# A change to a kernel

A Trainium2 kernel in Tile. Each change is traced through the code before it is run; then its result is given, and at the end why.

## The inputs

From the reference program:

~~~python
D_MODEL = 1024
BATCH = 1
SEQ = 256
DEPTH = 2
HGRN_HEADS = 8
HGRN_EXPAND = 128
HGRN_VDIM = 128
HGRN_KEY_WIDTH = HGRN_HEADS * HGRN_EXPAND
HGRN_VAL_WIDTH = HGRN_HEADS * HGRN_VDIM
HGRN_SCALE = HGRN_EXPAND ** -0.5
CHUNK = 64
F_MIN = 1e-6
CONV_CH = D_MODEL
CONV_K = 3
D_FF = 2816
N_EXPERTS = 8
TOP_K = 2
EPS = 1e-6
N_DENSE = (DEPTH + 1) // 2
N_MOE = DEPTH // 2
IN_SPLITS = (HGRN_KEY_WIDTH, HGRN_KEY_WIDTH, HGRN_VAL_WIDTH, HGRN_VAL_WIDTH,
             CONV_CH, CONV_CH, CONV_CH, D_MODEL, D_MODEL)
IN_WIDTH = sum(IN_SPLITS)
HEAD_DIM = 64
ROT_DIM = HEAD_DIM // 4
ROPE_THETA = 500000.0
Q_BLOCK = 128
NEG = -1e30
PLE_DIM = 256
DA_HEADS = 4
DA_QK = DA_HEADS * 2 * HEAD_DIM
DA_VDIM = 2 * HEAD_DIM
DA_WIDTH = DA_HEADS * DA_VDIM
DSA_HEADS = 8
DSA_WIDTH = DSA_HEADS * HEAD_DIM
IDX_HEADS = 8
IDX_DIM = 64
DSA_TOPK_MAX = 256
NSA_GROUPS = 2
NSA_HPG = 4
NSA_HEADS = NSA_GROUPS * NSA_HPG
NSA_WIDTH = NSA_HEADS * HEAD_DIM
KV_C = NSA_GROUPS * HEAD_DIM
CMP_LEN = 32
def setup_inputs(seed=0):
    out = dict(first_inputs(seed))
    for name, value in second_inputs(seed + 1).items():
        if name != "x":
            out[name + "_2"] = value
    return out
def setup_inputs(seed=0):
    import zlib
    import numpy as np
    out = dict(_drawn_inputs(seed))
    spreads = {}
    factors = {'lower_bounds': 4.711,
     'norm_g_2': 3.622,
     'diff_lambda_2': 3.309,
     'diff_subln_g_2': 8.0,
     'cmp_pe_k_2': 8.0,
     'cmp_pe_v_2': 4.64,
     'ple_norm_g_2': 70.36,
     'final_norm_g_2': 22.705}
    for name, (base, spread) in spreads.items():
        noise = np.random.default_rng([zlib.crc32(name.encode()), seed]).standard_normal(out[name].shape)
        drawn = base * np.exp(spread * noise) if base else spread * noise
        out[name] = __import__('jax').numpy.asarray(drawn.astype(out[name].dtype))
    for name, factor in factors.items():
        out[name] = (out[name] * factor).astype(out[name].dtype)
    return out
~~~

## The kernel

This version passes the check below. Parts that the changes do not touch are left out, as marked.

~~~python
import math
from contextlib import ExitStack
import concourse.bass as bass
import concourse.tile as tile
from concourse import mybir
from concourse._compat import with_exitstack
F32 = mybir.dt.float32
F32R = mybir.dt.float32r
BF16 = mybir.dt.bfloat16
I32 = mybir.dt.int32
U32 = mybir.dt.uint32
AF = mybir.ActivationFunctionType
OP = mybir.AluOpType
AX = mybir.AxisListType
P = 128
T = 256
D = 1024
KB = 8
HEADS = 8
FF = 2816
NE = 8
EPS = 1e-6
F_MIN = 1e-6
HSCALE = 128 ** -0.5
NEG = -1e30
class _Op:
    def __init__(self, hi, lo, per):
        self.hi, self.lo, self.per = hi, lo, per
    def _get(self, ts, kb, n):
        t, r = ts[kb // self.per], kb % self.per
        return t[:, r:r + n, :]
    def h(self, kb):
        return self._get(self.hi, kb, 1)[:, 0, :]
    def l(self, kb):
        return self._get(self.lo, kb, 1)[:, 0, :]
    def pair(self, u):
        return [self._get(t, 2 * u, 2).rearrange("p a t -> p (a t)") for t in (self.hi, self.lo)]
class _Squares:
    def __init__(self, k):
        self.k = k
        self.acc = k.act.tile([P, 2, T], F32, tag=k.sqtag, name="sqa", bufs=2)
    def add(self, u, scale=None):
        k, nc = self.k, self.k.nc
        dst = self.acc if u == 0 else k.t512().rearrange("p (a t) -> p a t", a=2)
        for j in range(1 if scale is None else 2):
            s = slice(None) if scale is None else slice(j, j + 1)
            src = k.xT[:, 2 * u:2 * u + 2, :][:, s, :]
            sc = 1.0 if scale is None else scale[:, 2 * u + j:2 * u + j + 1]
            nc.scalar.activation(dst[:, s, :], src, AF.Square, scale=sc)
        if u:
            nc.gpsimd.tensor_add(self.acc, self.acc, dst)
    def mean(self):
        k, nc = self.k, self.k.nc
        ps = k.psa()
        for i in range(2):
            for j in range(2):
                nc.tensor.matmul(ps[:, i * P:(i + 1) * P], self.acc[:, j, i * P:(i + 1) * P], k.ones,
                                 start=j == 0, stop=j == 1)
        ms = k.sml.tile([P, 2], F32, tag="ms", name="ms")
        nc.vector.tensor_scalar(ms, ps[:, 0:T].rearrange("p (i c) -> p i c", i=2)[:, :, 0], 1.0 / D, None, OP.mult)
        return ms
class _Norm:
    def __init__(self, k, col):
        self.k, self.col = k, col
        self.x = k.kop_pair()
        self.sq = _Squares(k)
    def block(self, u):
        k = self.k
        for m in (2 * u, 2 * u + 1):
            k.split(self.x.h(m), self.x.l(m), k.xT[:, m, :], self.col[:, m:m + 1])
        self.sq.add(u)
    def finish(self):
        k = self.k
        self.rt = k.rsqrt(self.sq.mean(), 2)
        self.rb = k.bcast_rows(self.rt, "rb")
        return self
class _Route:
    def __init__(self, k, col, rw):
        self.k, self.col, nc = k, col, k.nc
        self.xw = k.slot(0, name="xw")
        self.hh = k.act.tile([P, 2, D], F32R, tag="s1", name="hh")
        self.hl = k.act.tile([P, 2, D], F32R, tag="s2", name="hl")
        self.rw = k.sml.tile([P, KB, NE], F32, tag="rw", name="rw", bufs=1)
        nc.scalar.dma_start(self.rw, rw.rearrange("(kb p) e -> p kb e", p=P))
        self.lg = k.psa()
        self.sq = _Squares(k)
    def block(self, u):
        k, nc, PE = self.k, self.k.nc, self.k.nc.tensor
        for m in (2 * u, 2 * u + 1):
            nc.scalar.activation(self.xw[:, m, :], k.xT[:, m, :], AF.Copy, scale=self.col[:, m:m + 1])
            PE.matmul(self.lg[0:NE, 0:T], self.rw[:, m, :], self.xw[:, m, :], start=m == 0, stop=m == KB - 1)
        self.sq.add(u)
        ps = k.psa()
        for i in range(2):
# ... lines 95 to 99 left out
    def finish(self):
        self.rt = self.k.rsqrt(self.sq.mean(), 2)
        return self
class _Norm2:
    def __init__(self, k):
        self.k = k
        self.x = k.kop_pair()
        self.wf = k.vcol("final_norm", 0)
        self.sq = [_Squares(k), _Squares(k)]
        for u in range(4):
            for m in (2 * u, 2 * u + 1):
                k.split(self.x.h(m), self.x.l(m), k.xT[:, m, :], k.wfg[:, m:m + 1])
            self.sq[0].add(u)
            self.sq[1].add(u, self.wf)
        if k.stop == "blk1":
            self.finish()
    def finish(self):
        k, nc = self.k, self.k.nc
        V = nc.vector
        ms1, ms2 = self.sq[0].mean(), self.sq[1].mean()
        r1 = k.rsqrt(ms1, 2)
        t = k.sml.tile([P, 2], F32, tag="n2t", name="n2t")
        V.tensor_mul(t, r1, r1)
        V.tensor_mul(t, t, ms2)
        r2 = k.rsqrt(t, 2)
        self.rt = k.sml.tile([P, 2], F32, tag="n2r", name="n2r")
        V.tensor_mul(self.rt, r1, r2)
        self.rb = k.bcast_rows(self.rt, "rb")
        r1b = k.bcast_rows(r1, "rb")
        for m in range(KB):
            V.scalar_tensor_tensor(k.xT[:, m, :], k.xT[:, m, :], self.wf[:, m:m + 1], r1b, OP.mult, OP.mult)
        return self
class _Final:
    def __init__(self, k):
        self.k = k
        self.sq = _Squares(k)
        self.y = [k.act.tile([P, 4, T], F32, tag="t4", name="yf", bufs=5) for _ in range(2)]
        self.col = k.vcol("final_norm_g_2", 0)
    def block(self, u):
        k, nc = self.k, self.k.nc
        for m in (2 * u, 2 * u + 1):
            nc.vector.tensor_scalar(self.y[m // 4][:, m % 4, :], k.xT[:, m, :], self.col[:, m:m + 1], None, OP.mult)
        self.sq.add(u)
    def finish(self):
        k, nc = self.k, self.k.nc
        rt = k.rsqrt(self.sq.mean(), 2)
        for i in range(2):
            for hf in range(2):
                ps = k.psa()
                for j in range(4):
                    nc.tensor.transpose(ps[:, j * P:(j + 1) * P], self.y[hf][:, j, i * P:(i + 1) * P], k.ident)
                t = k.t512()
                k.scaled(t, ps, rt[:, i:i + 1])
                nc.sync.dma_start(k.out[0, i * P:(i + 1) * P, hf * 512:hf * 512 + 512], t)
class _Kernel:
    def __init__(self, ctx, tc, a, out):
        self.ctx, self.tc, self.nc, self.a, self.out = ctx, tc, tc.nc, a, out
        pool = lambda name, bufs, **kw: ctx.enter_context(tc.tile_pool(name=name, bufs=bufs, **kw))
        self.cst = pool("cst", 1)
        self.tmp = pool("tmp", 4)
    def pools(self, ctx, n, raw, wsp, kop, kper, pg, pa):
        self.sqtag = ("xl", "sqa")[n - 1]
        pool = lambda name, bufs, **kw: ctx.enter_context(self.tc.tile_pool(name=f"{name}{n}", bufs=bufs, **kw))
        self.kper = kper
        self.sml = pool("sml", 3)
        self.rawp = pool("rawp", raw)
        self.wsp = pool("wsp", wsp)
        self.kop = pool("kop", kop)
        self.act = pool("act", 1)
        self.pg = pool("pg", pg, space=bass.MemoryType.PSUM)
        self.pa = pool("pa", pa, space=bass.MemoryType.PSUM)
    def kop_pair(self, nkb=KB):
        per = self.kper
        mk = lambda: [self.kop.tile([P, per, T], F32R, tag="kop", name="kop") for _ in range(0, nkb, per)]
        return _Op(mk(), mk(), per)
    def psg(self):
        return self.pg.tile([P, 512], F32, tag="pg", name="pg")
    def psa(self):
        return self.pa.tile([P, 512], F32, tag="pa", name="pa")
    def t512(self):
        return self.tmp.tile([P, 512], F32, tag="t512", name="t512")
    def split(self, hi, lo, src, scale):
        nc = self.nc
        nc.scalar.activation(hi, src, AF.Copy, scale=scale)
        nc.vector.scalar_tensor_tensor(lo, src, scale, hi.bitcast(F32), OP.mult, OP.subtract)
    def split1(self, hi, lo, src):
        nc = self.nc
        nc.scalar.activation(hi, src, AF.Copy)
        nc.vector.tensor_sub(lo, src, hi.bitcast(F32))
    def load(self, src, shape):
        n = math.prod(shape)
        raw = self.rawp.tile([P, 2048], F32, tag="raw", name="raw")
        v = raw[:, :n]
        if len(shape) == 2:
            v = v.rearrange("p (a b) -> p a b", a=shape[0])
        self.nc.sync.dma_start(v, src)
        return v
    def wsplit(self, raw, shape):
        n = math.prod(shape)
        hi = self.wsp.tile([P, 1024], F32R, tag="whi", name="whi")
        lo = self.wsp.tile([P, 1024], F32R, tag="wlo", name="wlo")
        h = hi[:, :n].rearrange("p (a b) -> p a b", a=shape[0])
        l = lo[:, :n].rearrange("p (a b) -> p a b", a=shape[0])
        self.split1(h, l, raw)
        return h, l
    def mm3(self, out, ahi, alo, bhi, blo, start, stop):
        mm = self.nc.tensor.matmul
        mm(out, ahi, bhi, start=start, stop=False)
        mm(out, ahi, blo, start=False, stop=False)
        mm(out, alo, bhi, start=False, stop=stop)
    def gemm_fm(self, w, x, nkb, c0, ncols, evict):
        ucols = 2048 // nkb
        ccols = 1024 // nkb
        bank = None
        m = 0
        for u0 in range(0, ncols, ucols):
            n = min(ucols, ncols - u0)
            raw = self.load(
                w[:, c0 + u0:c0 + u0 + n].rearrange("(kb p) c -> p kb c", p=P), (nkb, n))
            for q0 in range(0, n, ccols):
                whi, wlo = self.wsplit(raw[:, :, q0:q0 + ccols], (nkb, ccols))
                for b in range(ccols // P):
                    if m % 2 == 0:
                        bank = self.psg()
                    o = bank[:, (m % 2) * T:(m % 2) * T + T]
                    for kb in range(nkb):
                        ws = slice(b * P, b * P + P)
                        self.mm3(o, whi[:, kb, ws], wlo[:, kb, ws], x.h(kb), x.l(kb),
                                 kb == 0, kb == nkb - 1)
                    if m % 2:
                        evict(m // 2, bank)
                    m += 1
    def gemm_tm(self, w, x, c0, ncols, evict):
        for u0 in range(0, ncols, 512):
            n = min(512, ncols - u0)
# ... lines 235 to 248 left out
    def bc2(self, rb):
        return rb.unsqueeze(1).to_broadcast([P, 2, T])
    def rsqrt(self, ms, n, tag="rt"):
        nc = self.nc
        e = self.sml.tile([P, n], F32, tag=tag + "e", name="rse")
        nc.vector.tensor_scalar(e, ms, EPS, None, OP.add)
        r = self.sml.tile([P, n], F32, tag=tag, name="rs")
        nc.gpsimd.tensor_tensor(r, e, self.mhalf[:, :n], OP.pow)
        return r
    def bcast_rows(self, rt, tag):
        nc = self.nc
        ps = self.psa()
        for i in range(2):
            nc.tensor.matmul(ps[:, i * P:i * P + P], rt[:, i:i + 1].to_broadcast([P, P]), self.ident,
                             start=True, stop=True)
        rb = self.sml.tile([P, T], F32, tag=tag, name="rb", bufs=2)
        nc.vector.tensor_copy(rb, ps[:, :T])
        return rb
    def setup(self):
        nc, cst, a = self.nc, self.cst, self.a
        g = nc.gpsimd
        def mk(name, shape, dt=F32):
            return cst.tile(shape, dt, tag=name, name=name)
# ... lines 272 to 276 left out
        self.upper = self.act.tile([P, P], F32, tag="upper", name="upper")
        g.affine_select(self.upper, self.ones, pattern=[[1, P]], base=0, channel_multiplier=-1,
                        compare_op=OP.is_gt, fill=0.0)
        self.xT = mk("xT", [P, KB, T])
        self.mhalf = mk("mhalf", [P, 16])
        nc.vector.memset(self.mhalf, -0.5)
        rows1 = self.act.tile([P, P], F32, tag="s1", name="rows1")
# ... lines 284 to 297 left out
        rows2 = self.act.tile([P, P], F32, tag="s2", name="rows2")
# ... lines 299 to 303 left out
        for i, nm in enumerate(("cmp_pe_k_2", "cmp_pe_v_2")):
# ... lines 305 to 307 left out
        ps = self.psa()
# ... lines 309 to 313 left out
        w = self.sml.tile([P, 8], F32, tag="lbm", name="lbm", bufs=1)
        e0 = self.sml.tile([P, 8], F32, tag="lbe0", name="lbe0", bufs=1)
        e1 = self.sml.tile([P, 8], F32, tag="lbe1", name="lbe1", bufs=1)
# ... lines 317 to 332 left out
        xt = self.act.tile([P, 2, D], F32, tag="s0", name="xtok")
# ... lines 334 to 336 left out
        mk1 = lambda name, shape: self.act.tile(shape, F32, tag=name, name=name)
# ... lines 338 to 359 left out
        self.lm["d"] = m
    def vcol(self, name, layer, n=8):
        r = self.col[name] + layer * n
        return self.v1[:, r:r + n]
    def load_x(self, nxt):
        nc = self.nc
        for u in range(4):
            ps = self.psa()
            for j in range(2):
                for i in range(2):
                    nc.tensor.transpose(ps[:, (j * 2 + i) * P:(j * 2 + i + 1) * P],
                                        self.x0[:, i, (2 * u + j) * P:(2 * u + j + 1) * P], self.ident)
            nc.scalar.copy(self.xT[:, 2 * u:2 * u + 2, :].rearrange("p a t -> p (a t)"), ps)
            nxt.block(u)
    def add_x(self, u, ps, nxt):
        xs = self.xT[:, 2 * u:2 * u + 2, :].rearrange("p a t -> p (a t)")
        self.nc.vector.tensor_add(xs, xs, ps)
        nxt.block(u)
    def slot(self, i, shape=(P, KB, T), name=None):
        return self.act.tile(list(shape), F32, tag=f"s{i}", name=name or f"s{i}")
    def mixer(self, layer, nrm, nxt):
        nc, a = self.nc, self.a
        V, A = nc.vector, nc.scalar
# ... lines 383 to 388 left out
        rv = self.sml.tile([P, 2], F32, tag="rv", name="rv")
        V.tensor_scalar(rv, nrm.rt, 0.5 * HSCALE, None, OP.mult)
        rh = self.sml.tile([P, 2], F32, tag="rh", name="rh")
        V.tensor_scalar(rh, nrm.rt, 0.5, None, OP.mult)
        rsq = self.sml.tile([P, T], F32, tag="rsq", name="rsq", bufs=1)
        V.tensor_mul(rsq, nrm.rb, nrm.rb)
        lf, kk, cum, q = (self.slot(i) for i in range(4))
        def ev_f(u, ps):
            V.tensor_tensor(pr(lf, u), f3(ps), rb2, OP.mult)
            A.activation(pr(kk, u), pr(lf, u), AF.Sigmoid, scale=-1.0)
            A.activation(pr(lf, u), pr(lf, u), AF.Sigmoid)
            if layer:
                for h in (2 * u, 2 * u + 1):
                    V.tensor_scalar(lf[:, h, :], lf[:, h, :], self.omlb[:, h:h + 1], self.lb[:, h:h + 1],
                                    OP.mult, OP.add)
                    V.tensor_scalar(kk[:, h, :], kk[:, h, :], self.omlb[:, h:h + 1], None, OP.mult)
            V.tensor_scalar(pr(lf, u), pr(lf, u), F_MIN, None, OP.max)
# ... lines 406 to 410 left out
        def ev_q(u, ps):
            V.tensor_tensor(pr(q, u), f3(ps), rb2, OP.mult)
            t = self.t512()
            A.activation(t, pr(q, u).rearrange("p a t -> p (a t)"), AF.Tanh, scale=0.5)
            V.scalar_tensor_tensor(pr(q, u), f3(t), 1.0, pr(q, u), OP.add, OP.mult)
# ... lines 416 to 418 left out
        def ev_v(c, n, i, ps):
            A.activation(v[:, i, c:c + n], ps, AF.Copy, scale=rv[:, i:i + 1])
        def ev_g(c, n, i, ps):
            t = self.t512()
            A.activation(t, ps, AF.Tanh, scale=rh[:, i:i + 1])
            V.tensor_scalar(g[:, i, c:c + n], ps, nrm.rt[:, i:i + 1], None, OP.mult)
            V.scalar_tensor_tensor(g[:, i, c:c + n], t, 1.0, g[:, i, c:c + n], OP.add, OP.mult)
# ... lines 426 to 429 left out
        vt = self.act.tile([P, KB, T + 2], F32, tag="s5", name="vt")
        V.memset(vt[:, :, 0:2], 0.0)
        cc = self.kop_pair()
        def ev_b(u, ps):
            V.tensor_tensor(vt[:, 2 * u:2 * u + 2, 2:], f3(ps), self.bc2(rsq), OP.mult)
        def ev_u(u, ps):
            s = vt[:, 2 * u:2 * u + 2, 2:]
            V.tensor_tensor(s, f3(ps), s, OP.mult)
# ... lines 438 to 450 left out
        def ev_gate(t):
            def ev(u, ps):
                V.tensor_tensor(pr(t, u), f3(ps), rb2, OP.mult)
                A.activation(pr(t, u), pr(t, u), AF.Tanh, scale=0.5)
            return ev
        def ev_yb(u, ps):
            V.scalar_tensor_tensor(pr(tb, u), pr(tb, u), 1.0, f3(ps), OP.add, OP.mult)
# ... lines 458 to 470 left out
        def ev_ya(u, ps):
            t = pr(ta, u)
            V.scalar_tensor_tensor(t, t, 1.0, f3(ps), OP.add, OP.mult)
            V.tensor_add(t, t, pr(tb, u))
            self.split(*mg.pair(u), t.rearrange("p a t -> p (a t)"), 0.5)
# ... lines 476 to 479 left out
    def hgrn(self, grp, layer, lf, kk, cum, q, v, g, o):
        nc = self.nc
        V, A, PE = nc.vector, nc.scalar, nc.tensor
        hs = slice(2 * grp, 2 * grp + 2)
        tl = lambda nm, bufs=1: self.act.tile([P, 512], F32, tag=nm, name=nm, bufs=bufs)
# ... lines 485 to 499 left out
        et = self.sml.tile([P, 2, 4], F32, tag="het", name="het")
        A.activation(et.rearrange("p h c -> p (h c)").unsqueeze(2), tot, AF.Exp)
        fq = self.sml.tile([P, 2, 2, 2], F32, tag="hfq", name="hfq")
# ... lines 503 to 505 left out
        kx = self.act.tile([P, 2, 2, 64], F32, tag="kx", name="kx")
        qx = self.act.tile([P, 2, 2, 64], F32, tag="qx", name="qx")
        V.tensor_tensor(kx, hc(ke)[:, :, 0:2, :], fq[:, :, 0, :].unsqueeze(3).to_broadcast([P, 2, 2, 64]), OP.mult)
        V.tensor_tensor(qx, hc(qe)[:, :, 2:4, :], fq[:, :, 1, :].unsqueeze(3).to_broadcast([P, 2, 2, 64]), OP.mult)
        s = self.act.tile([P, 4, P], F32, tag="hs", name="hs")
        b4 = lambda t: t.rearrange("p (a t) -> p a t", a=4)
        def level(h, l, r):
            ps = self.psa()
            for i in range(4):
                PE.matmul(ps[:, i * P:i * P + P], b4(l)[:, i, :], b4(r)[:, i, :], start=True, stop=True)
            mk = self.lm[h].unsqueeze(1).to_broadcast([P, 4, P])
            if h == 32:
                V.tensor_tensor(s, b4(ps), mk, OP.mult)
            else:
                V.copy_predicated(s, mk.bitcast(U32), b4(ps))
# ... lines 521 to 540 left out
        ps = self.psa()
# ... lines 542 to 544 left out
        s2 = self.act.tile([P, 2, P], F32, tag="hs2", name="hs2")
        ps = self.psa()
# ... lines 547 to 556 left out
        sq = self.t512()
        A.activation(sq, po, AF.Square)
        ss = self.sml.tile([P, 4], F32, tag="hss", name="hss")
# ... lines 560 to 572 left out
    def dense(self, j, nrm, nxt):
        nc, a = self.nc, self.a
        V, A = nc.vector, nc.scalar
        nrm.finish()
        rb2 = self.bc2(nrm.rb)
        rhb = self.sml.tile([P, T], F32, tag="rsq", name="rhb", bufs=1)
# ... lines 579 to 581 left out
        ghi = [self.act.tile([P, KB, T], F32R, tag=f"s{i}", name=f"ghi{i}") for i in range(3)]
        glo = [self.act.tile([P, KB, T], F32R, tag=f"s{i + 3}", name=f"glo{i}") for i in range(3)]
# ... lines 584 to 598 left out
        w2 = a["dense_w2"][j]
# ... lines 600 to 615 left out
    def moe(self, j, nrm):
        nc, a = self.nc, self.a
        V, A, PE = nc.vector, nc.scalar, nc.tensor
        sm = lambda shape, tag, dt=F32: self.sml.tile(shape, dt, tag=tag, name=tag, bufs=1)
        lt = sm([NE, T], "lt")
        V.tensor_copy(lt, nrm.lg[0:NE, 0:T])
        ps = self.psa()
# ... lines 623 to 628 left out
        iot = self.act.tile([P, 2, P], F32, tag="kx", name="iot")
        nc.gpsimd.iota(iot, pattern=[[P, 2], [1, P]], base=0, channel_multiplier=0, allow_small_or_imprecise_dtypes=True)
        sel = sm([P, 2, NE], "sel")
# ... lines 632 to 638 left out
        V.tensor_copy(ix, i8[:, :, 0:2])
        V.tensor_tensor(oh2, iota8.unsqueeze(1).unsqueeze(1).to_broadcast([P, 2, 2, NE]),
                        ix.unsqueeze(3).to_broadcast([P, 2, 2, NE]), OP.is_equal)
        V.tensor_add(sel, oh2[:, :, 0, :], oh2[:, :, 1, :])
        ps = self.psa()
        s16 = [sel[:, i, :].unsqueeze(1).to_broadcast([P, 16, NE]) for i in range(2)]
        p3 = ps.rearrange("p (b n e) -> p b n e", b=4, e=NE)
        PE.matmul(p3[:, 0], self.upper, s16[0], start=True, stop=True)
# ... lines 647 to 649 left out
        PE.matmul(p3[:, 2], self.ones, s16[1], start=False, stop=True)
        pos = sm([P, 2, NE], "pos")
        V.tensor_copy(pos, p3[:, 0:2, 0, :])
        cmx = sm([P, 1], "cmx")
        V.tensor_reduce(cmx, p3[:, 2, 0, :], AX.X, OP.max)
        over = sm([P, 1], "over", I32)
        V.tensor_scalar(over, cmx, float(P), None, OP.is_gt)
        nrm.finish()
        tw = sm([P, 2, 2], "tw")
        V.tensor_sub(tw[:, :, 1], m8[:, :, 1], m8[:, :, 0])
        V.tensor_mul(tw[:, :, 1], tw[:, :, 1], nrm.rt)
        A.activation(tw[:, :, 1], tw[:, :, 1], AF.Exp)
        V.tensor_scalar(tw[:, :, 0], tw[:, :, 1], 1.0, None, OP.add)
        V.reciprocal(tw[:, :, 0], tw[:, :, 0])
        V.tensor_mul(tw[:, :, 1], tw[:, :, 1], tw[:, :, 0])
        gr = sm([P, 2, NE, 2], "gr")
        gt = sm([P, 2, NE], "gt")
        w8 = lambda n: tw[:, :, n:n + 1].to_broadcast([P, 2, NE])
        V.tensor_tensor(gr[:, :, :, 0], oh2[:, :, 0, :], w8(0), OP.mult)
        V.tensor_tensor(gt, oh2[:, :, 1, :], w8(1), OP.mult)
        V.tensor_add(gr[:, :, :, 0], gr[:, :, :, 0], gt)
        V.tensor_copy(gr[:, :, :, 1], nrm.rt.unsqueeze(2).to_broadcast([P, 2, NE]))
        def run(base):
            self.experts(j, nrm, iot[:, base, :], pos, sel, gr)
        run(0)
        cond = nc.values_load(over[0:1, 0:1], min_val=0, max_val=1)
        with self.tc.If(cond > 0):
            run(1)
    def experts(self, j, nrm, iot, pos, sel, gr):
        nc, a = self.nc, self.a
        V, A, PE = nc.vector, nc.scalar, nc.tensor
        hh, hl = nrm.hh, nrm.hl
        oh = self.act.tile([P, 2, NE, P], F32R, tag="s3", name="oh")
        oht = self.act.tile([P, NE, T], F32R, tag="s4", name="oht")
        gs = self.sml.tile([P, NE, 4], F32, tag="gs", name="gs", bufs=1)
        def places(pr):
            for e in (2 * pr, 2 * pr + 1):
                for i in range(2):
                    V.tensor_scalar(oh[:, i, e, :], iot, pos[:, i, e:e + 1], sel[:, i, e:e + 1],
                                    OP.is_equal, OP.mult)
        def rows(pr):
# ... lines 691 to 697 left out
            for n in range(2):
                e = 2 * pr + n
                for i in range(2):
                    PE.matmul(ps[:, n * P:(n + 1) * P].rearrange("p (c r) -> p c r", r=2), oh[:, i, e, :].bitcast(F32),
                              gr[:, i, e:e + 1, :].to_broadcast([P, 64, 2]), start=i == 0, stop=i == 1)
            g = gs[:, 2 * pr:2 * pr + 2, :]
            V.tensor_copy(g[:, :, 0:2], ps[:, 0:2 * P].rearrange("p (n c) -> p n c", n=2)[:, :, 0:2])
# ... lines 705 to 721 left out
        def scatter(pr):
            yhi, ylo = yv(ys_[pr].hi[0]), yv(ys_[pr].lo[0])
            for u in range(4):
                ps = self.psa()
                for m in range(2):
                    o = ps[:, m * T:(m + 1) * T]
                    ds = slice((2 * u + m) * P, (2 * u + m + 1) * P)
                    for q in range(2):
                        PE.matmul(o, yhi[:, q, ds], oht[:, 2 * pr + q, :], start=q == 0, stop=False)
                        PE.matmul(o, ylo[:, q, ds], oht[:, 2 * pr + q, :], start=False, stop=q == 1)
                xs = self.xT[:, 2 * u:2 * u + 2, :].rearrange("p a t -> p (a t)")
                V.tensor_add(xs, xs, ps)
        def up(e, f0, n):
            x = xs_[e // 2]
            es = slice(e % 2 * P, e % 2 * P + P)
            ab = []
            uk = 2048 // n
            for w in (a["expert_w1"][j, e], a["expert_w3"][j, e]):
                bank = self.psg()
                for k0 in range(0, KB, uk):
                    raw = self.load(w[k0 * P:(k0 + uk) * P, f0:f0 + n].rearrange("(kb p) c -> p kb c", p=P), (uk, n))
                    for c0 in range(0, uk, uk // 2):
                        whi, wlo = self.wsplit(raw[:, c0:c0 + uk // 2, :], (uk // 2, n))
                        for c in range(uk // 2):
                            kb = k0 + c0 + c
                            self.mm3(bank[:, :n], x.h(kb)[:, es], x.l(kb)[:, es], whi[:, c, :], wlo[:, c, :],
                                     kb == 0, kb == KB - 1)
                ab.append(bank[:, :n])
            t = self.t512()[:, :n]
            A.activation(t, ab[0], AF.Tanh, scale=gs[:, e, 3:4])
            V.scalar_tensor_tensor(t, t, 1.0, ab[0], OP.add, OP.mult)
            V.scalar_tensor_tensor(t, t, gs[:, e, 2:3], ab[1], OP.mult, OP.mult)
            return t
        def down(e, f0, n, par, t):
            if f0 == 0:
                acc_[e] = [self.psa(), self.psa()]
            acc = acc_[e]
# ... lines 759 to 761 left out
            ghi = self.act.tile([P, 512], F32R, tag=("qe", "ke")[par], name="ghi")
            glo = self.act.tile([P, 512], F32R, tag=("dq", "dk")[par], name="glo")
            self.split1(ghi[:, :n], glo[:, :n], ps[:, :n])
            w2 = a["expert_w2"][j, e]
            for k0 in range(0, n // P, 2):
                r0 = f0 + k0 * P
                raw = self.load(w2[r0:r0 + 2 * P, :].rearrange("(kb p) c -> p kb c", p=P), (2, D))
                for c in range(2):
                    whi, wlo = self.wsplit(raw[:, c:c + 1, :], (1, D))
                    ks = slice((k0 + c) * P, (k0 + c + 1) * P)
                    first = f0 == 0 and k0 + c == 0
                    last = f0 + (k0 + c + 1) * P == FF
                    for h in range(2):
                        cs = slice(h * 512, h * 512 + 512)
                        self.mm3(acc[h], ghi[:, ks], glo[:, ks], whi[:, 0, cs], wlo[:, 0, cs], first, last)
            if f0 + n < FF:
                return
            if e % 2 == 0:
# ... lines 780 to 800 left out
    def dump(self):
        nc = self.nc
        for i in range(2):
            for hf in range(2):
                ps = self.psa()
                for j in range(4):
                    nc.tensor.transpose(ps[:, j * P:j * P + P], self.xT[:, hf * 4 + j, i * P:i * P + P], self.ident)
                t = self.t512()
                nc.vector.tensor_copy(t, ps)
                nc.sync.dma_start(self.out[0, i * P:i * P + P, hf * 512:hf * 512 + 512], t)
    def setup2(self):
        nc, cst, a, sml = self.nc, self.cst, self.a, self.sml
        V, A, g = nc.vector, nc.scalar, nc.gpsimd
        def mk(name, shape, dt=F32):
            return cst.tile(shape, dt, tag=name, name=name)
        def tp(name, shape, dt=F32):
            return sml.tile(shape, dt, tag="c2" + name, name=name, bufs=1)
        self.identb = mk("identb", [P, P], BF16)
        V.tensor_copy(self.identb, self.ident)
        tri = self.tmp.tile([P, P], F32, tag="t512", name="tri")
# ... lines 821 to 865 left out
        dl = self.tmp.tile([P, 2, 4, 64], F32, tag="t512", name="dl")
        nc.scalar.dma_start(dl.rearrange("p l c d -> p (l c d)"),
                            a["diff_lambda_2"].rearrange("l c d -> (l c d)").partition_broadcast(P))
        pr = self.tmp.tile([P, 2, 2, 64], F32, tag="t512", name="pr")
# ... lines 870 to 882 left out
        self.wfg = mk("wfg", [P, KB])
        V.tensor_mul(self.wfg, self.vcol("final_norm", 0), self.vcol("norm_g_2", 0))
    def rope(self, z, c0, nh):
        V = self.nc.vector
# ... lines 887 to 902 left out
    def turn(self, z, cols, dst):
        nc = self.nc
        for b0 in range(0, len(cols), 2):
            blk = cols[b0:b0 + 2]
            ps = self.psa()
            for j, c in enumerate(blk):
                for i in range(2):
                    n = j * 2 + i
                    nc.tensor.transpose(ps[:, n * P:(n + 1) * P], z[:, i, c:c + P], self.ident)
            d = dst[:, b0:b0 + len(blk), :].rearrange("p a t -> p (a t)")
            self.evict(d, ps[:, :len(blk) * T])
    def twice(self, z, cols):
        zd = self.act.tile([P, 2, 512], F32, tag="t4", name="zd", bufs=5)
        for n, c in enumerate(cols):
            d = zd[:, :, n * P:(n + 1) * P].rearrange("p i (a d) -> p i a d", a=2)
            self.nc.vector.tensor_copy(d, z[:, :, c:c + 64].unsqueeze(2).to_broadcast([P, 2, 2, 64]))
        return zd
# ... lines 920 to 933 left out
    def evict(self, dst, ps):
        self.flip ^= 1
        if self.flip:
            self.nc.scalar.copy(dst, ps)
        else:
            self.nc.vector.tensor_copy(dst, ps)
    def scaled(self, dst, ps, scale):
        self.flip ^= 1
        if self.flip:
            self.nc.scalar.activation(dst, ps, AF.Copy, scale=scale)
        else:
            self.nc.vector.tensor_scalar(dst, ps, scale, None, OP.mult)
    def scores(self, q, k, bias):
        nc = self.nc
        V, A, PE = nc.vector, nc.scalar, nc.tensor
        ps = self.psa()
# ... lines 950 to 960 left out
        m = self.sml.tile([P, 2], F32, tag="amax", name="amax")
# ... lines 962 to 964 left out
        p = self.act.tile([P, 3 * P], F32, tag="p", name="p", bufs=4)
        sm = self.sml.tile([P, 2], F32, tag="asum", name="asum", bufs=6)
# ... lines 967 to 969 left out
    def av(self, p, v, o0, o1):
        PE = self.nc.tensor
        ps = self.psa()
        for i in range(3):
            PE.transpose(ps[:, i * P:(i + 1) * P], p[:, i * P:(i + 1) * P], self.ident)
        pt = self.act.tile([P, 3 * P], F32, tag="pt", name="pt", bufs=2)
        self.evict(pt, ps[:, :3 * P])
        PE.matmul(o0, pt[:, 0:P], v(0), start=True, stop=True)
        PE.matmul(o1, pt[:, P:2 * P], v(0), start=True, stop=False)
        PE.matmul(o1, pt[:, 2 * P:], v(1), start=False, stop=True)
    def heads4(self, qt, q, k, bias, v):
        o = [self.psa(), self.psa()]
        rs = self.sml.tile([P, 2, 4], F32, tag="brs", name="brs")
        for n in range(4):
            h = 4 * q + n
            p, s = self.scores(qt[:, h // 2, :], k(h), bias)
            self.nc.vector.reciprocal(rs[:, :, n], s)
            hs = slice(n * P, (n + 1) * P)
            self.av(p, v, o[0][:, hs], o[1][:, hs])
        return o, rs
    def silu2(self, z):
        for i in range(2):
            t = self.t512()
            self.nc.scalar.activation(t, z[:, i, :], AF.Tanh, scale=0.5)
            self.nc.vector.scalar_tensor_tensor(z[:, i, :], t, 1.0, z[:, i, :], OP.add, OP.mult)
    def branch(self, og, scale):
        op = self.kop_pair(4)
        for u in range(2):
            ps = self.psa()
            for j in range(2):
                for i in range(2):
                    n = j * 2 + i
                    c = (2 * u + j) * P
                    self.nc.tensor.transpose(ps[:, n * P:(n + 1) * P], og[:, i, c:c + P], self.ident)
            self.split(*op.pair(u), ps, scale)
        return op
    def layer2(self, l, nrm, nxt):
        nc, a = self.nc, self.a
        V, A, PE = nc.vector, nc.scalar, nc.tensor
        act, sml = self.act, self.sml
# ... lines 1010 to 1015 left out
        b4 = h4 = lambda t: t.rearrange("p (h d) -> p h d", h=4)
        def to(tile_, c0):
            def ev(c, n, i, ps):
                self.scaled(tile_[:, i, c0 + c:c0 + c + n], ps, rt[:, i:i + 1])
            return ev
        def parts(*ps_):
            def ev(c, n, i, ps):
                for f, wd, t, c0 in ps_:
                    lo, hi = max(f, c), min(f + wd, c + n)
                    if lo < hi:
                        self.scaled(t[:, i, c0 + lo - f:c0 + hi - f], ps[:, lo - c:hi - c], rt[:, i:i + 1])
            return ev
        kv = act.tile([P, 2, 2, T], F32, tag="t4", name="kvt", bufs=5)
        zkv = act.tile([P, 2, 256], F32, tag="vc", name="zkv")
# ... lines 1030 to 1041 left out
        for s, nm in enumerate(("k", "v")):
            w1 = self.load(a[f"cmp_w1_{nm}_2"][l].rearrange("(lp p) d f -> (p d) lp f", p=2), (16, P))
            pe = self.v2[:, 20 + 32 * s + 16 * l:36 + 32 * s + 16 * l]
            kx = act.tile([P, 16, 30], F32, tag="kx", name="kx")
# ... lines 1046 to 1054 left out
            u = sml.tile([30, P], F32, tag="hu", name="hu", bufs=2)
# ... lines 1056 to 1062 left out
            hd = sml.tile([P, 2, 16], F32, tag="hd" + nm, name="hd", bufs=1)
# ... lines 1064 to 1066 left out
        w2k = sml.tile([P, 2, 64], F32, tag="w2k", name="w2k", bufs=1)
        w2v = sml.tile([P, 64], F32, tag="w2v", name="w2v", bufs=1)
# ... lines 1069 to 1071 left out
        ps = self.psa()
        PE.matmul(ps[:, 0:32], w2k.rearrange("p a d -> p (a d)"), hid[0].rearrange("p g n -> p (g n)"),
                  start=True, stop=True)
        kcb = act.tile([P, 640], F32, tag="kcb", name="kcb")
# ... lines 1076 to 1080 left out
        ps = self.psa()
        hv = sml.tile([P, 2, 4, 16], F32, tag="hv", name="hv", bufs=1)
        V.tensor_copy(hv, hid[1].unsqueeze(2).to_broadcast([P, 2, 4, 16]))
        PE.matmul(ps[:, 0:64], hv.rearrange("p g h n -> p (g h n)"), w2v, start=True, stop=True)
        vcb = act.tile([P, 8, 64], F32, tag="vcb", name="vcb")
        V.tensor_tensor(vcb, ps[:, 0:64].unsqueeze(1).to_broadcast([P, 8, 64]),
                        self.hblk.unsqueeze(2).to_broadcast([P, 8, 64]), OP.mult)
        zq = act.tile([P, 2, 1152], F32, tag="zq", name="zq")
        va = act.tile([P, 2, 512], F32, tag="va", name="va")
        ga = act.tile([P, 2, 512], F32, tag="zg", name="ga", bufs=2)
# ... lines 1091 to 1094 left out
        qt = act.tile([P, 4, T], F32, tag="t4", name="qt", bufs=5)
        self.turn(zq, [0, 128, 256, 384], qt)
        kz = [act.tile([P, 2, 2, T], F32, tag="t4", name="kz", bufs=5) for _ in range(2)]
# ... lines 1098 to 1100 left out
        for h in range(4):
# ... lines 1102 to 1105 left out
            r0 = sml.tile([P, 2], F32, tag="ar0", name="ar0")
            r1 = sml.tile([P, 2], F32, tag="ar1", name="ar1")
# ... lines 1108 to 1116 left out
        for i in range(2):
            sq = self.t512()
            A.activation(sq, oa[i], AF.Square)
            ss = sml.tile([P, 4], F32, tag="hss", name="ass")
# ... lines 1121 to 1126 left out
        zq = act.tile([P, 2, 1152], F32, tag="zq", name="zqb")
        vb = act.tile([P, 2, P], F32, tag="vb", name="vb")
        nc.gpsimd.memset(vb[:, :, 64:P], 0.0)
        gb = act.tile([P, 2, 512], F32, tag="zg", name="gb", bufs=2)
        iw = act.tile([P, 2, 8], F32, tag="iw", name="iw")
# ... lines 1132 to 1136 left out
        qt = act.tile([P, 4, T], F32, tag="t4", name="bqt", bufs=5)
        it = act.tile([P, 4, T], F32, tag="t4", name="iqt", bufs=5)
        kt = act.tile([P, 2, 2, T], F32, tag="t4", name="bkt", bufs=5)
# ... lines 1140 to 1143 left out
        sc = act.tile([P, 3 * P], F32, tag="sc", name="sc")
# ... lines 1145 to 1159 left out
        for i, s in ih:
            for _ in range(8):
                m8 = sml.tile([P, 8], F32, tag="top8", name="top8")
                V.max(m8, sc[:, s])
                V.match_replace(sc[:, s], m8, sc[:, s], -3e38)
        sb = act.tile([P, 3 * P], BF16, tag="sb", name="sb")
# ... lines 1166 to 1176 left out
        zq = act.tile([P, 2, 1152], F32, tag="zq", name="zqc")
        vc = act.tile([P, 2, 256], F32, tag="vc", name="vc")
        gc = act.tile([P, 2, 512], F32, tag="zg", name="gc", bufs=2)
        gg = act.tile([P, 2, 24], F32, tag="gg", name="gg")
# ... lines 1181 to 1183 left out
        qc = act.tile([P, 4, T], F32, tag="t4", name="qct", bufs=5)
# ... lines 1185 to 1187 left out
        qt = act.tile([P, 4, T], F32, tag="t4", name="cqt", bufs=5)
        self.turn(zq, [0, 128, 256, 384], qt)
        ks = act.tile([P, 2, 2, T], F32, tag="t4", name="kst", bufs=5)
        kw = act.tile([P, 2, 2, T], F32, tag="t4", name="kwt", bufs=5)
# ... lines 1192 to 1197 left out
        og = act.tile([P, 2, 512], F32, tag="va", name="ogc")
        for i in range(2):
# ... lines 1200 to 1203 left out
            t = sml.tile([P, 8, 16], F32, tag="cs", name="cs", bufs=2)
# ... lines 1205 to 1208 left out
            m = sml.tile([P, 8], F32, tag="cmax", name="cmax")
# ... lines 1210 to 1218 left out
            pt = sml.tile([P, P], F32, tag="cpt", name="cpt", bufs=2)
# ... lines 1220 to 1237 left out
        mgt = act.tile([P, 3, KB, T], F32, tag="mg", name="mgt")
        def ev_m(u, ps):
            n, q = u // 4, u % 4
            t = mgt[:, n, 2 * q:2 * q + 2, :]
            V.tensor_tensor(t, f3(ps), rb2, OP.mult)
            A.activation(t, t, AF.Tanh, scale=0.5)
        self.gemm_fm(w, x, KB, 5600, 3 * D, ev_m)
        mo = []
        def ev_up(n):
            def ev(u, ps):
                t = mgt[:, n, 2 * u:2 * u + 2, :]
                V.scalar_tensor_tensor(t, t, 1.0, f3(ps), OP.add, OP.mult)
                if n:
                    o = mgt[:, 0, 2 * u:2 * u + 2, :]
                    V.tensor_add(o, o, t)
                if n == 2:
                    self.split(*mo[0].pair(u), o.rearrange("p a t -> p (a t)"), 0.5)
            return ev
        for n, b in enumerate((bra, brb, brc)):
            if n == 2:
                mo.append(self.kop_pair())
            self.gemm_fm(a["w_up_2"][l, n], b, 4, 0, D, ev_up(n))
        n2 = _Norm(self, self.vcol("ple_norm_g_2", l))
        self.gemm_fm(a["w_out_2"][l], mo[0], KB, 0, D, lambda u, ps: self.add_x(u, ps, n2))
        if self.stop == f"att{l}":
            return n2
        pt = act.tile([P, 2, 256], F32, tag="va", name="ptok")
        for i in range(2):
            nc.scalar.dma_start(pt[:, i, :], a["p_2"][l, 0, i * P:(i + 1) * P, :])
        ps = self.psa()
# ... lines 1268 to 1274 left out
        gt = act.tile([P, KB, T], F32, tag="zq", name="gt")
        rb2n = self.bc2(n2.rb)
        def ev_g(u, ps):
            t = gt[:, 2 * u:2 * u + 2, :]
            V.tensor_tensor(t, f3(ps), rb2n, OP.mult)
            A.activation(t, t, AF.Tanh, scale=0.5)
        self.gemm_fm(a["w_ple_gate_2"][l], n2.x, KB, 0, D, ev_g)
        nx = nxt()
        def ev_p(u, ps):
            t = gt[:, 2 * u:2 * u + 2, :]
            V.scalar_tensor_tensor(t, t, 1.0, f3(ps), OP.add, OP.mult)
            xs = self.xT[:, 2 * u:2 * u + 2, :]
            V.scalar_tensor_tensor(xs, t, 0.5, xs, OP.mult, OP.add)
            nx.block(u)
        self.gemm_fm(a["w_ple_2"][l], po, 2, 0, D, ev_p)
        return nx
    def run(self, stop=None):
        self.stop = stop
        self.flip = 0
        V = self.vcol
        with ExitStack() as c1:
            self.pools(c1, 1, raw=4, wsp=4, kop=6, kper=8, pg=4, pa=4)
            self.setup()
            n = _Norm(self, V("norm_mix", 0))
            self.load_x(n)
            self.setup2()
            n = self.mixer(0, n, lambda: _Norm(self, V("norm_ffn", 0)))
            if stop == "mix0":
                return self.dump()
            n = self.dense(0, n, lambda: _Norm(self, V("norm_mix", 1)))
            if stop == "ffn0":
                return self.dump()
            n = self.mixer(1, n, lambda: _Route(self, V("norm_ffn", 1), self.a["router_w"][0]))
            if stop == "mix1":
                return self.dump()
            self.moe(0, n)
            if stop == "ffn1":
                return self.dump()
        with ExitStack() as c2:
            self.pools(c2, 2, raw=3, wsp=3, kop=10, kper=4, pg=3, pa=5)
            n = _Norm2(self)
            if stop == "blk1":
                return self.dump()
            n = self.layer2(0, n, lambda: _Norm(self, V("norm_g_2", 1)))
            if stop in ("att0", "ple0"):
                return self.dump()
            n = self.layer2(1, n, lambda: _Final(self))
            if stop in ("att1", "ple1"):
                return self.dump()
            n.finish()
@with_exitstack
def tile_kernel(ctx: ExitStack, tc: tile.TileContext, a, out, stop=None):
    _Kernel(ctx, tc, a, out).run(stop)
_INS = [
    "x", "w_in", "lower_bounds", "hgrn_norm_w", "conv_w", "w_proj_hgrn", "w_proj_conv", "w_out", "norm_mix",
    "norm_ffn", "dense_w1", "dense_w3", "dense_w2", "router_w", "expert_w1", "expert_w3", "expert_w2",
    "final_norm", "p_2", "positions_2", "norm_g_2", "w_in_2", "diff_lambda_2", "diff_subln_g_2", "cmp_pe_k_2",
    "cmp_w1_k_2", "cmp_w2_k_2", "cmp_pe_v_2", "cmp_w1_v_2", "cmp_w2_v_2", "w_up_2", "w_out_2", "ple_norm_g_2",
    "w_ple_2", "w_ple_gate_2", "final_norm_g_2",
]
def kernel(**inputs):
# ... lines 1336 to 1340 left out
    for name in _INS:
        v = np.ascontiguousarray(inputs[name])
        arrays[f"in_{name}_dram"] = v
        args[name] = nc.dram_tensor(f"in_{name}_dram", v.shape, mybir.dt.from_np(v.dtype), kind="ExternalInput").ap()
    out = nc.dram_tensor("out_0_dram", (1, T, D), F32, kind="ExternalOutput").ap()
# ... lines 1346 to 1350 left out
~~~

## The check

Each version is built for the chip and then run in the instruction-level simulator with its race detector on. The run must end, and the outputs must be finite and agree with the reference within bounds. A version can fail by a data race, a semaphore race, a deadlock, NaN or inf, wrong values, a read of memory that it has not written, or a refusal by the build. The simulator fills memory that was never written with NaN and refuses most reads of bytes that still belong to an earlier tile. Tile gives a tile its slot at its first write; tiles of one tag take their slots in the order in which the code first writes them, while other ready work may be reordered; a deadlock over slots is found when the kernel is built.

## Change 1, to the kernel above

~~~diff
--- before.py
+++ after.py
@@ -102,25 +102,38 @@
         return self
 class _Norm2:
     def __init__(self, k):
-        self.k = k
+        self.k, nc = k, k.nc
+        V, PE = nc.vector, nc.tensor
+        self.wf = k.vcol("final_norm", 0)
         self.x = k.kop_pair()
-        self.wf = k.vcol("final_norm", 0)
-        self.sq = [_Squares(k), _Squares(k)]
+        for m in range(KB):
+            k.split(self.x.h(m), self.x.l(m), k.xT[:, m, :], k.wfg[:, m:m + 1])
+        w2 = k.sml.tile([P, KB, 2], F32, tag="n2w", name="n2w", bufs=1)
+        V.memset(w2, 1.0)
+        V.tensor_mul(w2[:, :, 1], self.wf, self.wf)
+        ps = [k.psa(), k.psa()]
         for u in range(4):
-            for m in (2 * u, 2 * u + 1):
-                k.split(self.x.h(m), self.x.l(m), k.xT[:, m, :], k.wfg[:, m:m + 1])
-            self.sq[0].add(u)
-            self.sq[1].add(u, self.wf)
+            sq = k.t512()
+            nc.scalar.activation(sq, k.xT[:, 2 * u:2 * u + 2, :].rearrange("p a t -> p (a t)"), AF.Square)
+            for m in range(2):
+                for i in range(2):
+                    n = 2 * m + i
+                    PE.matmul(ps[i][:, 0:P].rearrange("p (c r) -> p c r", r=2), sq[:, n * P:(n + 1) * P],
+                              w2[:, 2 * u + m:2 * u + m + 1, :].to_broadcast([P, 64, 2]),
+                              start=u == m == 0, stop=u == 3 and m == 1)
+        ms = k.sml.tile([P, 2, 2], F32, tag="n2ms", name="n2ms", bufs=1)
+        for i in range(2):
+            V.tensor_scalar(ms[:, i, :], ps[i][:, 0:2], 1.0 / D, None, OP.mult)
+        self.ms = [ms[:, :, n] for n in range(2)]
         if k.stop == "blk1":
             self.finish()
     def finish(self):
         k, nc = self.k, self.k.nc
         V = nc.vector
-        ms1, ms2 = self.sq[0].mean(), self.sq[1].mean()
-        r1 = k.rsqrt(ms1, 2)
+        r1 = k.rsqrt(self.ms[0], 2)
         t = k.sml.tile([P, 2], F32, tag="n2t", name="n2t")
         V.tensor_mul(t, r1, r1)
-        V.tensor_mul(t, t, ms2)
+        V.tensor_mul(t, t, self.ms[1])
         r2 = k.rsqrt(t, 2)
         self.rt = k.sml.tile([P, 2], F32, tag="n2r", name="n2r")
         V.tensor_mul(self.rt, r1, r2)
@@ -157,13 +170,13 @@
         pool = lambda name, bufs, **kw: ctx.enter_context(tc.tile_pool(name=name, bufs=bufs, **kw))
         self.cst = pool("cst", 1)
         self.tmp = pool("tmp", 4)
-    def pools(self, ctx, n, raw, wsp, kop, kper, pg, pa):
+        self.rawp = [pool("rawp", 3)]
+        self.wsp = [pool("wsp", 3)]
+    def pools(self, ctx, n, kop, kper, pg, pa):
         self.sqtag = ("xl", "sqa")[n - 1]
         pool = lambda name, bufs, **kw: ctx.enter_context(self.tc.tile_pool(name=f"{name}{n}", bufs=bufs, **kw))
         self.kper = kper
         self.sml = pool("sml", 3)
-        self.rawp = pool("rawp", raw)
-        self.wsp = pool("wsp", wsp)
         self.kop = pool("kop", kop)
         self.act = pool("act", 1)
         self.pg = pool("pg", pg, space=bass.MemoryType.PSUM)
@@ -188,7 +201,8 @@
         nc.vector.tensor_sub(lo, src, hi.bitcast(F32))
     def load(self, src, shape):
         n = math.prod(shape)
-        raw = self.rawp.tile([P, 2048], F32, tag="raw", name="raw")
+        self.nraw += 1
+        raw = self.rawp[(self.nraw % 4 == 0, 0, 1)[self.xbuf]].tile([P, 2048], F32, tag="raw", name="raw")
         v = raw[:, :n]
         if len(shape) == 2:
             v = v.rearrange("p (a b) -> p a b", a=shape[0])
@@ -196,8 +210,10 @@
         return v
     def wsplit(self, raw, shape):
         n = math.prod(shape)
-        hi = self.wsp.tile([P, 1024], F32R, tag="whi", name="whi")
-        lo = self.wsp.tile([P, 1024], F32R, tag="wlo", name="wlo")
+        self.nwsp += 1
+        pool = self.wsp[(self.nwsp % 4 == 0, 0, 1)[self.xbuf]]
+        hi = pool.tile([P, 1024], F32R, tag="whi", name="whi")
+        lo = pool.tile([P, 1024], F32R, tag="wlo", name="wlo")
         h = hi[:, :n].rearrange("p (a b) -> p a b", a=shape[0])
         l = lo[:, :n].rearrange("p (a b) -> p a b", a=shape[0])
         self.split1(h, l, raw)
@@ -669,13 +685,29 @@
         V.tensor_tensor(gt, oh2[:, :, 1, :], w8(1), OP.mult)
         V.tensor_add(gr[:, :, :, 0], gr[:, :, :, 0], gt)
         V.tensor_copy(gr[:, :, :, 1], nrm.rt.unsqueeze(2).to_broadcast([P, 2, NE]))
-        def run(base):
-            self.experts(j, nrm, iot[:, base, :], pos, sel, gr)
-        run(0)
         cond = nc.values_load(over[0:1, 0:1], min_val=0, max_val=1)
+        pre = self.expert_loads(j)
+        self.xbuf = 2
         with self.tc.If(cond > 0):
-            run(1)
-    def experts(self, j, nrm, iot, pos, sel, gr):
+            self.experts(j, nrm, iot[:, 1, :], pos, sel, gr, {})
+        self.xbuf = 0
+        self.nraw = self.nwsp = 3
+        self.experts(j, nrm, iot[:, 0, :], pos, sel, gr, pre)
+    def expert_loads(self, j):
+        pre = {}
+        self.xbuf = 1
+        for w in range(2):
+            for k0 in (0, 4):
+                raw = self.up_unit(j, 0, w, 0, 512, k0)
+                pre[w, k0] = [raw[:, c:c + 2, :] for c in (0, 2)]
+        for c, u in enumerate(((0, 0), (0, 0), (0, 4))):
+            pre[u][c % 2] = self.wsplit(pre[u][c % 2], (2, 512))
+        return pre
+    def up_unit(self, j, e, w, f0, n, k0):
+        src = self.a[("expert_w1", "expert_w3")[w]][j, e]
+        uk = 2048 // n
+        return self.load(src[k0 * P:(k0 + uk) * P, f0:f0 + n].rearrange("(kb p) c -> p kb c", p=P), (uk, n))
+    def experts(self, j, nrm, iot, pos, sel, gr, pre):
         nc, a = self.nc, self.a
         V, A, PE = nc.vector, nc.scalar, nc.tensor
         hh, hl = nrm.hh, nrm.hl
@@ -736,12 +768,17 @@
             es = slice(e % 2 * P, e % 2 * P + P)
             ab = []
             uk = 2048 // n
-            for w in (a["expert_w1"][j, e], a["expert_w3"][j, e]):
+            for w in range(2):
                 bank = self.psg()
                 for k0 in range(0, KB, uk):
-                    raw = self.load(w[k0 * P:(k0 + uk) * P, f0:f0 + n].rearrange("(kb p) c -> p kb c", p=P), (uk, n))
-                    for c0 in range(0, uk, uk // 2):
-                        whi, wlo = self.wsplit(raw[:, c0:c0 + uk // 2, :], (uk // 2, n))
+                    cs = range(0, uk, uk // 2)
+                    if e == f0 == 0 and pre:
+                        parts = pre[w, k0]
+                    else:
+                        raw = self.up_unit(j, e, w, f0, n, k0)
+                        parts = [raw[:, c0:c0 + uk // 2, :] for c0 in cs]
+                    for c0, part in zip(cs, parts):
+                        whi, wlo = part if isinstance(part, tuple) else self.wsplit(part, (uk // 2, n))
                         for c in range(uk // 2):
                             kb = k0 + c0 + c
                             self.mm3(bank[:, :n], x.h(kb)[:, es], x.l(kb)[:, es], whi[:, c, :], wlo[:, c, :],
@@ -1290,10 +1327,13 @@
         return nx
     def run(self, stop=None):
         self.stop = stop
-        self.flip = 0
+        self.flip = self.nraw = self.nwsp = 0
         V = self.vcol
         with ExitStack() as c1:
-            self.pools(c1, 1, raw=4, wsp=4, kop=6, kper=8, pg=4, pa=4)
+            self.pools(c1, 1, kop=6, kper=8, pg=4, pa=4)
+            for ps, nm in ((self.rawp, "rawx"), (self.wsp, "wspx")):
+                ps.append(c1.enter_context(self.tc.tile_pool(name=nm, bufs=1)))
+            self.xbuf = 0
             self.setup()
             n = _Norm(self, V("norm_mix", 0))
             self.load_x(n)
@@ -1311,7 +1351,8 @@
             if stop == "ffn1":
                 return self.dump()
         with ExitStack() as c2:
-            self.pools(c2, 2, raw=3, wsp=3, kop=10, kper=4, pg=3, pa=5)
+            self.xbuf = 1
+            self.pools(c2, 2, kop=10, kper=4, pg=3, pa=5)
             n = _Norm2(self)
             if stop == "blk1":
                 return self.dump()
~~~

### Trace

**Step 1. The hunks in order.**
- `_Norm2`: the splits now come first. The two `_Squares` become one square tile per `u` (tag `t512`), matmuls into two `psa` banks, and new `sml` tiles `n2w` [P,8,2] and `n2ms` [P,2,2].
- `_Norm2.finish`: reads `self.ms[0]` and `self.ms[1]`.
- `_Kernel.__init__` and `pools`: `rawp` and `wsp` become lists. Element 0 is an outer pool of 3 bufs.
- `load` and `wsplit`: choose the pool by `xbuf` and by the counters `nraw`, `nwsp`.
- `moe`: `values_load` moves up, weights are preloaded, the If on base 1 comes first and base 0 afterwards.
- `expert_loads` and `up_unit` are new, and `up` consumes `pre`.
- `run`: counters, `rawx` and `wspx` with 1 buf in c1, and `xbuf` 0, then 1 in c2.

**Step 2. `_Norm2` shapes and layout.** The square tile flattens `xT[:, 2u:2u+2, :]` to 512 columns, so column = 256·a + token. With `n = 2 * m + i`, `sq[:, n * P:(n + 1) * P]` is feature block 2u+m, token half i. The rhs is `w2[:, 2 * u + m:2 * u + m + 1, :]`, the same block, [P,1,2] broadcast to [P,64,2]. The output is ps[i][:, 0:128] seen as [P,64,2]. For u=0, m=0, i=1, n=1: columns 128..255 with w2 block 0. Middle, u=2, m=1, i=0, n=2: columns 256..383 with block 5. Last, u=3, m=1, i=1, n=3: columns 384..511 with block 7. Column 0 sums x², column 1 sums wf²·x², since `memset(w2, 1.0)` is followed by `tensor_mul(w2[:, :, 1], self.wf, self.wf)`. That equals the old Square with scale wf.

**Step 3. Do the accumulation groups disturb each other?** `start=u == m == 0` means u==m and m==0, true only on the first trip, once for each i. The groups interleave, and the Trainium skill's PSUM page says that a first matmul clears the written bits of its whole bank in the quadrants it writes. Here `ps = [k.psa(), k.psa()]` gives two live tiles, each [P,512] F32, a full 2 KiB bank, so the clear on ps[1] cannot reach ps[0]. The last matmul has u=3, m=1, `stop` true. Both banks are held together out of 5, with nothing else asked from `pa` inside the loop.

**Step 4. Who writes what `finish` reads?** `V.tensor_scalar(ms[:, i, :], ps[i][:, 0:2], 1.0 / D, ...)` for i=0,1 fills all four values. `ms[:, :, n]` is [P,2] by token half, the shape `rsqrt` wants with n=2. `r1*r1*ms[1]` is the old product. `finish` then overwrites `xT`, after the squares and splits in code; Tile records that write-after-read. VectorE takes one PSUM input here, and ScalarE reads SBUF: legal operands. `n2w` and `n2ms` add 64 and 16 bytes before padding; kop takes 4 of 10.

**Step 5. Pools by count.** Before, c1 had 4 raw and 4 wsp, c2 had 3 and 3. Now c1 has 3+1 of each and c2 has 3 of each. Raw is 8 KiB each and wsp 4+4 KiB, so the totals match. The tuple `(self.nraw % 4 == 0, 0, 1)[self.xbuf]` yields False or True as index for `xbuf` 0, 0 for 1, and 1 for 2. The counter runs 1,2,3 to pool 0, 4 to pool 1, 5 to pool 0. Allocation 5 in pool 0 needs the slot of allocation 1, four back; 8 in pool 1 needs that of 4. So reuse distance is four throughout, as with 4 bufs. `xbuf` is set before `setup`, and in c2 it is 1, so the closed `rawx` is never indexed.

**Step 6. `expert_loads`: can four raw loads in three slots stall?** With `xbuf` 1, loads R1 (w0,k0=0), R2 (0,4), R3 (1,0), R4 (1,4) all go to pool 0. R4's write needs R1's slot, while the splits of R1 are written later in code. The loop `((0, 0), (0, 0), (0, 4))` splits both halves of R1 (c=0,1), then half 0 of R2 (c=2, c%2=0). After the first two, no accessor of R1 remains, because `pre[0,0]` now holds only tuples. Those splits need R1 and wsp slots, not R4, so ready work may run ahead of the R4 load. There is no cycle. The three splits fill exactly the three wsp slots.

**Step 7. The If body with single slots.** `xbuf` is 2, so both pools give 1 buf. `up` with `pre={}` takes the load branch: load, split half 0, matmuls, split half 1, matmuls, next load. Each slot is released by instructions already behind it. `down` splits `raw[:, c:c + 1, :]`, consumes it in both h, then moves on. R2..R4 and the three split pairs sit in pool 0, which the body never asks for.

**Step 8. Base 0 after the If.** `nraw = nwsp = 3`. `up(0, 0)`, w=0, k0=0: two tuples, no split. k0=4: a tuple, then R2 half 1 split with nwsp=4, pool 1, empty by then. w=1: R3 halves with nwsp=5,6 in pool 0, needing the slots of pre splits 1 and 2, whose matmuls came earlier; R4 with 7 (slot of split 3) and 8 (pool 1). Next load nraw=4 takes pool 1; 5,6,7 take the slots of R2..R4 in order. The rotation closes without a cycle. Preload shape is (4,512) and parts are (2,512), matching `uk=2048//n` for n=512. The chunk list is left out; `down`'s `ghi` of 512 columns fits n=512.

**Step 9. Does running base 1 first change values?** Both passes add into `xT` by `V.tensor_add(xs, xs, ps)`, and take `hh`, `hl`, `pos`, `sel`, `gr` made earlier. Gathers use `nrm.hh`, not `xT`; the gather lines are partly left out. Only the addition order changes. `over` is written by `V.tensor_scalar(over, cmx, float(P), ...)` before `values_load`. For the untaken branch, base 0 makes its own `oh`, `oht`, `gs`, so nothing written only inside the If is read later.

**Step 10. Last chunk and names.** n=256: uk=8, `cs` is 0 and 4, parts are [P,4,256], and the split shape (4,256) fits 1024. `parts`, `part` and `cs` are local to `up`. `w` is now an index used by `up_unit` and `pre[w, k0]` alone.

**Step 11. Weighing.** No step found a fault. The riskiest access is the R4 load into R1's slot, closed by both R1 halves being split in the `enumerate` loop before anything else needs R4. Some risk stays in the builder's handling of tiles held live across the If, and in the left-out expert schedule. The forecast is that the check will be passed.

Verdict before the run: it passes the check (chance of passing: 82 in 100).

### Result

The version passed the check.

## Why change 1 passed

A near version deadlocked:

~~~text
DeadlockException: Deadlock detected!
Tile raw_9189 (needed by I-9120, BassTileConditionalBlock from kernel.py::689) is waiting for a slot of tag 'raw' (without tag= or offset=, a tile's tag is its name) of pool 'rawp' (bufs=3); only 2 of that tag's slots are held (by raw_9108, raw_9110), but this control-flow block can't start until as many are free as its body uses.
If the tiles on a line above must be live at the same time, raise bufs= for their tag or give some of them another tag.
  line 1379, in kernel: with tile.TileContext(nc) as tc:
~~~

From that version to this one (the hunks that bear on the fault; 3 others are left out):

~~~diff
--- before.py
+++ after.py
@@ -112,5 +112,5 @@
         V.memset(w2, 1.0)
         V.tensor_mul(w2[:, :, 1], self.wf, self.wf)
-        ps = k.psa()
+        ps = [k.psa(), k.psa()]
         for u in range(4):
             sq = k.t512()
@@ -119,9 +119,10 @@
                 for i in range(2):
                     n = 2 * m + i
-                    PE.matmul(ps[:, i * P:(i + 1) * P].rearrange("p (c r) -> p c r", r=2), sq[:, n * P:(n + 1) * P],
+                    PE.matmul(ps[i][:, 0:P].rearrange("p (c r) -> p c r", r=2), sq[:, n * P:(n + 1) * P],
                               w2[:, 2 * u + m:2 * u + m + 1, :].to_broadcast([P, 64, 2]),
                               start=u == m == 0, stop=u == 3 and m == 1)
         ms = k.sml.tile([P, 2, 2], F32, tag="n2ms", name="n2ms", bufs=1)
-        V.tensor_scalar(ms, ps[:, 0:T].rearrange("p (i c) -> p i c", i=2)[:, :, 0:2], 1.0 / D, None, OP.mult)
+        for i in range(2):
+            V.tensor_scalar(ms[:, i, :], ps[i][:, 0:2], 1.0 / D, None, OP.mult)
         self.ms = [ms[:, :, n] for n in range(2)]
         if k.stop == "blk1":
@@ -202,5 +203,5 @@
         n = math.prod(shape)
         self.nraw += 1
-        raw = self.rawp[self.nraw % 4 == 0 and len(self.rawp) - 1].tile([P, 2048], F32, tag="raw", name="raw")
+        raw = self.rawp[(self.nraw % 4 == 0, 0, 1)[self.xbuf]].tile([P, 2048], F32, tag="raw", name="raw")
         v = raw[:, :n]
         if len(shape) == 2:
@@ -211,5 +212,5 @@
         n = math.prod(shape)
         self.nwsp += 1
-        pool = self.wsp[self.nwsp % 4 == 0 and len(self.wsp) - 1]
+        pool = self.wsp[(self.nwsp % 4 == 0, 0, 1)[self.xbuf]]
         hi = pool.tile([P, 1024], F32R, tag="whi", name="whi")
         lo = pool.tile([P, 1024], F32R, tag="wlo", name="wlo")
@@ -687,14 +688,19 @@
         cond = nc.values_load(over[0:1, 0:1], min_val=0, max_val=1)
         pre = self.expert_loads(j)
+        self.xbuf = 2
         with self.tc.If(cond > 0):
             self.experts(j, nrm, iot[:, 1, :], pos, sel, gr, {})
+        self.xbuf = 0
+        self.nraw = self.nwsp = 3
         self.experts(j, nrm, iot[:, 0, :], pos, sel, gr, pre)
     def expert_loads(self, j):
         pre = {}
+        self.xbuf = 1
         for w in range(2):
             for k0 in (0, 4):
-                pre[w, k0] = self.up_unit(j, 0, w, 0, 512, k0)
-        raw = pre[0, 0]
-        pre[0, 0] = [self.wsplit(raw[:, c:c + 2, :], (2, 512)) for c in (0, 2)]
+                raw = self.up_unit(j, 0, w, 0, 512, k0)
+                pre[w, k0] = [raw[:, c:c + 2, :] for c in (0, 2)]
+        for c, u in enumerate(((0, 0), (0, 0), (0, 4))):
+            pre[u][c % 2] = self.wsplit(pre[u][c % 2], (2, 512))
         return pre
     def up_unit(self, j, e, w, f0, n, k0):
~~~

The easiest place to break was the conditional block in `moe`. The tiles in `pre` are last read by the base-0 `experts` call after `with self.tc.If(cond > 0):`, so they stay held across it. The near version's message states the rule: a control-flow block cannot start until as many slots are free as its body uses. There `self.nraw % 4 == 0 and len(self.rawp) - 1` spread both the preloads and the body's loads over both pools. Two slots of `raw` in `rawp` (bufs=3) were held by raw_9108 and raw_9110, likely preloads. One slot was left, the body needed more, and the holders' readers came after the block.

Here `self.xbuf = 1` puts R2 to R4 and the three split pairs in element 0, and `self.xbuf = 2` puts all of the body's weight tiles in element 1, `rawx` and `wspx`. The body asks for no slot that a preload holds.

The near version had a second fault, not run because the build stopped. Both halves shared one bank, so by the PSUM page the `start` for i=1 clears the bits set for i=0, and the next i=0 matmul overwrites block 0's sum. `ps = [k.psa(), k.psa()]` prevents that.

On a chip. No chip run of this version is shown, and a pass in the simulator leaves that open.

The trace in hindsight. The forecast was right. Step 7 decided it: the preloads "sit in pool 0, which the body never asks for". It did not state the rule that the block waits for all its slots at once. Step 3 rightly closed the bank question.

Step 5 is false in "reuse distance is four throughout": in `expert_loads`, with `xbuf` 1, pool 0 alone gives three (R4 takes R1's slot, as step 6 says), and in the If body it is one.

Steps 8 to 10 rest partly on left-out lines of `experts`. The pass settles the doubt in step 11 about tiles held live across the If, as far as the build goes; whether the simulated input took the branch is not shown.

To carry over. When loads are hoisted above a Tile conditional block and consumed after it, check per pool and tag that the slots still held leave as many free as the block's body uses.
